# A change to a kernel

A Trainium2 kernel in raw Bass. Each change is traced through the code before it is run; then its result is given, and at the end why.

## The inputs

From the reference program:

~~~python
D_MODEL = 1024
BATCH = 1
SEQ = 256
DEPTH = 1
ATT_HEADS = 8
HEAD_DIM = 64
ATT_WIDTH = ATT_HEADS * HEAD_DIM
CONV_GROUPS = 8
CONV_WIDTH = D_MODEL - ATT_WIDTH
CONV_K = 3
FFN_CONV_K = 3
D_FF = 2816
Q_BLOCK = 128
RMS_EPS = 1e-6
IN_COLS = 3 * ATT_WIDTH + 3 * CONV_WIDTH + 2 * D_MODEL
IN_SPLITS = (ATT_WIDTH, 2 * ATT_WIDTH, 3 * ATT_WIDTH,
             3 * ATT_WIDTH + CONV_WIDTH, 3 * ATT_WIDTH + 2 * CONV_WIDTH,
             3 * ATT_WIDTH + 3 * CONV_WIDTH, 3 * ATT_WIDTH + 3 * CONV_WIDTH + D_MODEL)
GDN_HEADS = 8
GDN_DK = 128
GDN_DV = 128
GDN_CONV = 4
GDN_CHUNK = 64
FOX_HEADS = 8
FOX_DH = 128
FOX_BLOCK = 128
D_FF_2 = 4 * D_MODEL
EPS = 1e-6
GDN_QK_W = GDN_HEADS * GDN_DK
GDN_V_W = GDN_HEADS * GDN_DV
FOX_W = FOX_HEADS * FOX_DH
IN_SPLITS_2 = (GDN_QK_W, GDN_QK_W, GDN_V_W, GDN_V_W, GDN_HEADS, GDN_HEADS,
             FOX_W, FOX_W, FOX_W, FOX_HEADS, D_MODEL, D_MODEL)
N_IN = sum(IN_SPLITS_2)
_drawn_inputs = setup_inputs
def setup_inputs(seed=0):
    out = dict(first_inputs(seed))
    for name, value in second_inputs(seed + 1).items():
        if name != "x":
            out[name + "_2"] = value
    return out
def setup_inputs(seed=0):
    import zlib
    import numpy as np
    out = dict(_drawn_inputs(seed))
    spreads = {}
    factors = {'norm_mix_g_2': 7.848,
     'gdn_norm_g_2': 8.0,
     'fox_q_norm_g_2': 21.394,
     'fox_k_norm_g_2': 8.0,
     'norm_mlp_g_2': 16.811}
    for name, (base, spread) in spreads.items():
        noise = np.random.default_rng([zlib.crc32(name.encode()), seed]).standard_normal(out[name].shape)
        drawn = base * np.exp(spread * noise) if base else spread * noise
        out[name] = __import__('jax').numpy.asarray(drawn.astype(out[name].dtype))
    for name, factor in factors.items():
        out[name] = (out[name] * factor).astype(out[name].dtype)
    return out
~~~

## The kernel

This version passes the check below. Parts that the changes do not touch are left out, as marked.

~~~python
from contextlib import ExitStack
import concourse.bass as bass
from concourse import mybir
F32 = mybir.dt.float32
F32R = mybir.dt.float32r
ALU = mybir.AluOpType
ACT = mybir.ActivationFunctionType
AX = mybir.AxisListType.X
P = 128
T = 256
D = 1024
DC = D // P
NH = 8
DFF1 = 2816
FC1 = DFF1 // P
# ... lines 16 to 19 left out
NRAW = 3
NW = 3
AHEAD = 2
# ... lines 23 to 31 stand in the diff
EXP_LN = "natural_log_exp_and_others"
class Steps:
    def __init__(self, sem, *names):
        self.sem, self.names = sem, names
    def __call__(self, name, n=0):
        return self.sem, n * len(self.names) + self.names.index(name) + 1
class Side:
    def __init__(self):
        self.now = []
    def add(self, work):
        self.now.append(work)
    def tick(self):
        for work in list(self.now):
            if next(work, self) is self:
                self.now.remove(work)
# ... lines 47 to 67 left out
def pause(n):
    for _ in range(n):
        yield
def two_blocks(nc, x, norm_mix_pre, w_in, conv_mix_w, w_att_branch, w_conv_branch, w_out, norm_mix_post,
# ... lines 72 to 75 left out
    with ctx:
        base = 16640
        off = {"p": 0}
        def at(name, shape, o, dt=F32):
# ... lines 80 to 89 left out
        def steps(name, *names):
            return Steps(sem(name), *names)
        RAW = [fixed(f"raw{i}", [P, 2048]) for i in range(NRAW)]
        WH = [fixed(f"wh{i}", [P, 2048], F32R) for i in range(NW)]
        WL = [fixed(f"wl{i}", [P, 2048], F32R) for i in range(NW)]
# ... lines 95 to 97 left out
        ss = fixed("ss", [P, 4])
        rs = fixed("rs", [P, 4])
        factor = fixed("factor", [P, 2])
        XH = fixed("xh", [P, 8, T], F32R)
        XL = fixed("xl", [P, 8, T], F32R)
        XRES = fixed("xres", [P, 2, D])
        XS = fixed("xs", [P, 2, D])
        FG = fixed("fg", [P, 2, D])
# ... lines 106 to 120 left out
        CG = {"mix": 0, "ffn": 8, "mix2": 16, "mlp2": 24, "cmix": 32, "gn": 44, "fq": 45, "fk": 46,
# ... lines 122 to 145 left out
        m1H = reg("m1H", [P, 8, T], 0, F32R, place=STAYS)
        m1L = reg("m1L", [P, 8, T], 8, F32R, place=STAYS)
# ... lines 148 to 152 left out
        GN = reg("gn", [P, D], 52, place=STAYS)
# ... lines 154 to 196 left out
        sgb = [reg(f"sgb{i}", [P, 2, T], 76 + 2 * i, place=MOVES) for i in range(2)]
        f2H = reg("f2H", [P, FC2, T], 0, F32R, place=STAYS)
        f2L = reg("f2L", [P, FC2, T], 32, F32R, place=STAYS)
# ... lines 200 to 206 stand in the diff
            return PS[3 + 2 * a + h][:].rearrange("p (c t) -> p c t", c=4)
        def flat(ap):
            return ap.rearrange("p c t -> p (c t)")
# ... lines 210 to 223 left out
        ld_r, ld_rows, ld_hb, ld_gp, ld_gn, ld_gsw, stored = (
            sem(n) for n in ("ld_r", "ld_rows", "ld_hb", "ld_gp", "ld_gn", "ld_gsw", "stored"))
        N_ROWS = 14
        raw = [sem(f"raw_in{i}") for i in range(NRAW)]
        raw_rest = sem("raw_in_rest")
        hi = steps("w_hi", "half")
        lo = steps("w_lo", "half")
        lop = steps("w_lo_pool", "half")
        mm = steps("mm_end", "part")
# ... lines 233 to 236 left out
        nrs = steps("norm_rstd", "var", "pow")
        nsc = steps("norm_scaled", "lo", "up")
        ntr = steps("norm_turned", "turn")
        xth = steps("x_hi", "hi")
        xtl = steps("x_lo", "lo")
# ... lines 242 to 247 stand in the diff
        prs = steps("post_rstd", "var", "pow")
        px = steps("post_x", "x")
# ... lines 250 to 253 left out
        cva = steps("conv_act", "cc", "y0", "y1", "hi")
# ... lines 255 to 262 left out
        ymd = steps("y_att_dve", "m", "s", "lo")
        ymh = steps("y_att_hi", "hi")
# ... lines 265 to 267 left out
        fpr = steps("up_product", "pr")
# ... lines 269 to 341 left out
        units = []
        frees = []
# ... lines 344 to 406 left out
        NU = len(units)
# ... lines 408 to 410 left out
        def halves_of(u):
            kc = units[u][1]
            return (0, (kc + 1) // 2), ((kc + 1) // 2, kc)
        lo_at = {}
        n_lo = [0, 0]
        for u in range(NU):
            for h in range(2):
# ... lines 418 to 443 stand in the diff
            xv = x[0].rearrange("(a p) n -> p a n", p=P)
            chunks = "a (c p) -> (a c) p"
            def weights(u):
                src, s = units[u][0], u % NRAW
                if u >= NRAW:
                    e.wait_ge(*lo_at[u - NRAW, 0])
                    e.wait_ge(*lo_at[u - NRAW, 1])
                e.dma_start(tile_of(RAW, u), src).then_inc(raw[s], 16)
            for a in range(2):
                e.dma_start(XRES[:, a, :], xv[:, a, :]).then_inc(ld_x[a], 16)
            for k, signal in ((0, raw[0]), (4, raw_rest)):
                e.dma_start(tile_of(RAW, 0)[:, k:k + 4, :], units[0][0][:, k:k + 4, :]).then_inc(signal, 16)
# ... lines 456 to 469 left out
                            ).then_inc(ld_rows, 16)
            e.dma_start(R4[0:96, :], gdn_conv_w_2[0].rearrange(chunks, p=P)).then_inc(ld_rows, 16)
# ... lines 472 to 485 stand in the diff
                for a in range(2):
                    e.wait_ge(*fin("x", 2 * i + a))
                    e.dma_start(ov[:, a, 512 * i:512 * i + 512], XRES[:, a, 512 * i:512 * i + 512]).then_inc(stored, 16)
            e.wait_ge(stored, 64)
        def gpsimd(e):
            soon, side = Side(), Side()
# ... lines 492 to 545 left out
            def rstd(pows, a, total, summed):
                e.wait_ge(*summed)
                in_turn()
                signals(e.tensor_scalar(rs[:, a:a + 1], total, 1.0 / D, 1e-6, ALU.mult, ALU.add), pows)
                in_turn()
                signals(e.tensor_tensor(rs[:, 2 + a:3 + a], rs[:, a:a + 1], npow[:, 0:1], ALU.pow), pows)
            def low(u):
                k, kc = halves_of(u)[1]
                H, L, R = (tile_of(t, u)[:, k:kc, :] for t in (WH, WL, RAW))
                e.wait_ge(*hi("half", 2 * u + 1))
                in_turn()
                signals(e.tensor_tensor(L, R, H.bitcast(F32), ALU.subtract), lop)
# ... lines 558 to 560 left out
            def unit(u, at=None, begins=None):
                if u + AHEAD in POOL_HALF:
                    soon.add(later(lambda: low(u + AHEAD), 4))
                for t in range(1, ticks(u) + 1):
                    if t == at:
                        begins()
                    soon.tick()
                    side.tick()
            def part():
                for _ in range(4):
                    soon.tick()
                    side.tick()
# ... lines 573 to 589 left out
            def up_product(i):
                yield from pause(4)
                s = i % 2
                e.wait_ge(*fge("ge", i))
                in_turn()
                signals(e.tensor_tensor(ya[s][:], ya[s][:], yg[s][:], ALU.mult), fpr)
# ... lines 596 to 634 left out
            def o_norm(a):
# ... lines 636 to 638 left out
                signals(e.tensor_tensor(G_fac[:, a, :], G_os[:, a, :], npow[:, 0:8], ALU.pow), onP)
            constants()
            for a in range(2):
                rstd(nrs, a, ss[:, a:a + 1], nsq("sq", a))
            low(0)
            side.add(late_constants())
            for u in range(U_CV):
# ... lines 646 to 660 stand in the diff
                unit(u)
            for a in range(2):
                rstd(prs, a, ss[:, 2 + a:3 + a], pred("sum", 2 + a))
                e.wait_ge(*px("x", 2 + a))
                rstd(nrs, a, ss[:, a:a + 1], nsq("sq", 4 + a))
# ... lines 666 to 691 left out
        def vector(e):
            soon, side = Side(), Side()
            def low(u, h):
                k, kc = halves_of(u)[h]
                H, L, R = (tile_of(t, u)[:, k:kc, :] for t in (WH, WL, RAW))
                e.wait_ge(*hi("half", 2 * u + h))
                e.tensor_tensor(L, R, H.bitcast(F32), ALU.subtract).then_inc(lo.sem)
# ... lines 699 to 705 stand in the diff
            def unit(u, at=None, begins=None):
                if u == 0:
                    soon.add(later(lambda: (low(1, 0), low(1, 1)), 1))
                if u + AHEAD < NU:
                    soon.add(lows(u + AHEAD))
                for t in range(1, ticks(u) + 1):
                    if t == at:
                        begins()
                    soon.tick()
                    side.tick()
            def part(u=None):
                if u is not None:
                    soon.add(lows(u))
                for _ in range(4):
                    soon.tick()
                    side.tick()
            def copy(o, i):
                return e.tensor_copy(o, i)
            def mac(o, i, s, acc):
                return e.scalar_tensor_tensor(o, i, s, acc, ALU.mult, ALU.add)
            def end_of(u, part=1):
                e.wait_ge(*ended(u, part))
            def scaled(n, a):
                e.wait_ge(*nrs("pow", 2 * n + a))
                for k in (0, 512):
                    e.tensor_scalar(XS[:, a, k:k + 512], XRES[:, a, k:k + 512], rs[:, 2 + a:3 + a], None, ALU.mult
                                    ).then_inc(nsc.sem)
            def x_low(n, gcol, c):
                b = 3 + c // 2
                e.wait_ge(*xth("hi", 8 * turn_of(n) + (c | 1)))
                e.scalar_tensor_tensor(XL[:, c, :], PS[b][:, (c % 2) * 256:(c % 2 + 1) * 256], COLS[:, gcol + c:gcol + c + 1],
                                       XH[:, c, :].bitcast(F32), ALU.mult, ALU.subtract).then_inc(xtl.sem)
# ... lines 738 to 744 stand in the diff
                    e.tensor_reduce(ss[:, 2 + a:3 + a], gv_[:, 11, a, 0:2], AX, ALU.add).then_inc(pred.sem)
# ... lines 746 to 763 stand in the diff
                e.wait_ge(*gn("rest"))
                copy(COLS[:, 8:275], PS[7][:, 8:275]).then_inc(cols.sem)
# ... lines 766 to 779 left out
            def conv_mix(i):
# ... lines 781 to 784 left out
                for j in range(2):
                    e.wait_ge(*cva(f"y{j}", i))
                    mac(cvy[:, j, 1:T], pp[:, j, 0:T - 1], wc(j, 1), cvy[:, j, 1:T]).then_inc(cvd.sem)
                    e.wait_ge(*cvd(f"y1{j}", i))
                    mac(cvy[:, j, 2:T], pp[:, j, 0:T - 2], wc(j, 0), cvy[:, j, 2:T]).then_inc(cvd.sem)
            def conv_mix_low(i):
                yield from pause(2)
                e.wait_ge(*cva("hi", i))
                sl = slice(2 * i, 2 * i + 2)
                e.tensor_tensor(ycL[:, sl, :], cvy[:], ycH[:, sl, :].bitcast(F32), ALU.subtract).then_inc(cvd.sem)
            def y_att_low(i):
                sl = slice(2 * i, 2 * i + 2)
                e.wait_ge(*ymh("hi", i))
                e.tensor_tensor(m1L[:, sl, :], mt[i % 2][:], m1H[:, sl, :].bitcast(F32), ALU.subtract).then_inc(ymd.sem)
            def later(work, n):
                yield from pause(n)
                work()
            def up_conv(v):
                i = v // 2
                ps, dst, cbase = main_ps(U_UP + v), (ya, yg)[v % 2][i % 2], (CG["cfa"], CG["cfg"])[v % 2]
                for j in range(2):
                    for d in (1, 2):
                        c = cbase + FC1 * (2 - d) + 2 * i + j
                        e.wait_ge(*(fca("y1", v) if d == 1 else fcd(f"y1{j}", v)))
                        mac(dst[:, j, d:T], ps[:, j * 256:j * 256 + T - d], COLS[:, c:c + 1], dst[:, j, d:T]).then_inc(fcd.sem)
                    yield from pause(2)
            def f_low(i):
                yield from pause(10)
                sl = slice(2 * i, 2 * i + 2)
                e.wait_ge(*fhi("hi", i))
                e.tensor_tensor(fL[:, sl, :], ya[i % 2][:], fH[:, sl, :].bitcast(F32), ALU.subtract).then_inc(flo.sem)
            def small_weights_low():
                yield from pause(19)
                e.wait_ge(*gwh("hi"))
                e.tensor_tensor(gswL[:], gsw[:], gswH[:].bitcast(F32), ALU.subtract).then_inc(gwl.sem)
            def small():
# ... lines 821 to 823 left out
                copy(gst[:], ps[0:24, 0:256]).then_inc(sdv.sem)
                yield from pause(6)
                e.wait_ge(*spe("turn"))
                copy(gsm[:], ps[:, 256:304].rearrange("p (a n) -> p a n", a=2)).then_inc(sdv.sem)
# ... lines 828 to 853 left out
                copy(CX[:, 1, :], PS[4][0:NH, 256:512]).then_inc(sdv.sem)
# ... lines 855 to 857 left out
                copy(gv_[:, 2:5].rearrange("p n a h -> p (n a h)"), PS[5][:, 0:48]).then_inc(sdv.sem)
# ... lines 859 to 1035 left out
            def y_gdn_low(i):
                sl = slice(2 * i, 2 * i + 2)
                e.wait_ge(*ygh("hi", i))
# ... lines 1039 to 1045 left out
            copy(COLS[:, 0:8], PS[7][:, 0:8]).then_inc(cols.sem)
# ... lines 1047 to 1058 left out
            for i in range(2):
# ... lines 1060 to 1063 left out
                e.tensor_tensor(flat(pp[:]), main_ps(U_CV + 3 * i + 1), flat(ccs[:]), ALU.mult).then_inc(cvd.sem)
# ... lines 1065 to 1068 left out
                e.tensor_tensor(flat(cvy[:]), main_ps(U_CV + 3 * i + 2), flat(cvy[:]), ALU.mult).then_inc(cvd.sem)
# ... lines 1070 to 1079 left out
            for i in range(4):
# ... lines 1081 to 1085 left out
                if i >= 2:
                    e.wait_ge(*ymd("lo", i - 2))
                e.tensor_tensor(flat(m[:]), main_ps(U_YA + i), flat(sga[:, sl, :]), ALU.mult).then_inc(ymd.sem)
                e.wait_ge(*ymd("m", i))
                e.tensor_tensor(m[:], m[:], mcv[:, sl, :], ALU.add).then_inc(ymd.sem)
                if i < 3:
# ... lines 1092 to 1113 stand in the diff
                unit(v)
            u = U_DN + 5
            unit(u, 5, lambda: post(1, u, 0, 0))
            post(1, u, 0, 1)
            for v in range(U_DN + 6, AHEAD2[0]):
                unit(v)
            part(U_FQ - 1)
# ... lines 1121 to 1137 stand in the diff
            side.add(small())
            part(U_FQ + 4)
            side.add(fox_norm(1))
            part()
# ... lines 1142 to 1174 left out
            for i in range(4):
# ... lines 1176 to 1180 left out
                e.tensor_tensor(flat(v), main_ps(U_YG + i), flat(v), ALU.mult).then_inc(ygd.sem)
# ... lines 1182 to 1187 left out
            def out2(i, a):
                v = XRES[:, a, 512 * i:512 * i + 512]
                end_of(U_WO2 + 2 * i + 1, a)
                e.tensor_tensor(v, v, main_ps(U_WO2 + 2 * i + 1, a), ALU.add).then_inc(w2d.sem)
# ... lines 1192 to 1194 left out
            def last_factor(a):
                f = factor[:, a:a + 1]
                e.wait_ge(*nsq("sq", 6 + a))
                e.tensor_scalar(f, ss[:, a:a + 1], 1.0 / D, 1e-6, ALU.mult, ALU.add).then_inc(f3.sem)
# ... lines 1199 to 1201 left out
                e.tensor_tensor(f, f, rs[:, a:a + 1], ALU.mult).then_inc(f3.sem)
# ... lines 1203 to 1214 left out
            def final(i, a):
# ... lines 1216 to 1218 left out
                mac(v, main_ps(U_DN2 + 8 * i + 7, a), factor[:, a:a + 1], v).then_inc(fin.sem)
# ... lines 1220 to 1224 left out
        def scalar(e):
            soon, side = Side(), Side()
            def high(u, h):
                k, kc = halves_of(u)[h]
# ... lines 1229 to 1236 stand in the diff
            def second_high(u):
                yield
                high(u, 1)
            def unit(u, at=None, begins=None):
                if u == 0:
                    high(1, 0)
                    high(1, 1)
                if u + AHEAD < NU:
                    high(u + AHEAD, 0)
                    soon.add(second_high(u + AHEAD))
                for t in range(1, ticks(u) + 1):
                    if t == at:
                        begins()
                    soon.tick()
                    side.tick()
            def part(u=None):
                if u is not None:
                    high(u, 0)
                    soon.add(second_high(u))
                for _ in range(4):
                    soon.tick()
                    side.tick()
            def end_of(u, part=1):
                e.wait_ge(*ended(u, part))
            def copy(o, i, scale=1.0):
                return e.activation(o, i, ACT.Copy, scale=scale)
# ... lines 1263 to 1267 left out
            def squares(a, spare=XS):
                e.activation(spare[:, a, :], XRES[:, a, :], ACT.Square, accum_out=ss[:, a:a + 1]).then_inc(nsq.sem)
            def x_high(n, gcol, g):
                e.wait_ge(*ntr("turn", 4 * turn_of(n) + g))
# ... lines 1272 to 1274 left out
            def norm(n, gcol):
                for g in range(4):
                    x_high(n, gcol, g)
            def post(p, u, i, a):
                end_of(u, a)
                if p == 1:
# ... lines 1281 to 1288 stand in the diff
                z, O, o = PS[3 + 2 * s], PS[7], 64 * s
                me = att_act[s]
                for i in range(4):
                    yield
                    e.wait_ge(*att_pe[s]("z", i))
                    copy(zs[:], z[:, 0:384]).then_inc(me.sem)
# ... lines 1295 to 1305 left out
                    copy(oH[o:o + 64, i, :], O[o:o + 64, 0:256]).then_inc(me.sem)
                    yield from pause(2)
            def conv_mix_high(i):
                e.wait_ge(*cvd("cb", i))
                copy(ycH[:, 2 * i:2 * i + 2, :], cvy[:]).then_inc(cva.sem)
            def y_att_high(i):
                e.wait_ge(*ymd("s", i))
                copy(m1H[:, 2 * i:2 * i + 2, :], mt[i % 2][:]).then_inc(ymh.sem)
            def up_gelu(i):
# ... lines 1315 to 1319 left out
                copy(fH[:, 2 * i:2 * i + 2, :], ya[i % 2][:]).then_inc(fhi.sem)
            def small_weights_high():
                yield from pause(19)
                e.wait_ge(ld_gsw, 32)
                copy(gswH[:], gsw[:]).then_inc(gwh.sem)
# ... lines 1325 to 1493 left out
            def gate(u, dst, done, f=ACT.Sigmoid):
                end_of(u)
                e.activation(dst, main_ps(u).rearrange("p (c t) -> p c t", c=2), f).then_inc(done.sem)
# ... lines 1497 to 1513 left out
            def keep_half(u, a, dst, kept):
                end_of(u, a)
                copy(dst, main_ps(u, a)).then_inc(kept.sem)
# ... lines 1517 to 1521 left out
            for i in range(2):
# ... lines 1523 to 1526 left out
                copy(flat(ccs[:]), main_ps(U_CV + 3 * i)).then_inc(cva.sem)
# ... lines 1528 to 1530 left out
                if i:
                    e.wait_ge(*cvd("lo", i - 1))
# ... lines 1533 to 1548 left out
            for i in range(4):
                unit(U_YA + i)
                if i < 3:
# ... lines 1552 to 1572 stand in the diff
                    e.activation(dst[:, j, :], main_ps(U_UP + v)[:, j * 256:(j + 1) * 256], ACT.Identity,
# ... lines 1574 to 1579 stand in the diff
                side.add(fox_norm(n))
            for v in range(U_DN, U_DN + 5):
                unit(v)
            u = U_DN + 5
            unit(u, 5, lambda: post(1, u, 0, 0))
            post(1, u, 0, 1)
            for v in range(U_DN + 6, AHEAD2[0]):
                unit(v)
            part(U_FQ - 1)
            part(U_FQ)
            part()
            post(1, U_FQ - 1, 1, 0)
            e.wait_ge(*px("x", 2))
# ... lines 1593 to 1609 stand in the diff
            part()
            side.add(small())
            part(U_FQ + 4)
            keep_fqk(1)
            part()
# ... lines 1615 to 1690 left out
        def tensor(e):
            side = Side()
            def turn(o, i):
                return e.transpose(o, i, ident[:])
            def mul(o, l, r, start=True, stop=True):
                return e.matmul(o, l, r, start=start, stop=stop, skip_group_check=True)
            def unit(u, xh, xl, x_hi=None, x_lo=None, fresh=False, by_parts=False, from_norm=False, at=None, begins=None):
                _, kc, mode, bank, k0, first, done = units[u]
                half = (kc + 1) // 2
                H, L = tile_of(WH, u), tile_of(WL, u)
                every = 3 * 512 // COLUMNS[mode]
# ... lines 1702 to 1704 left out
                order = [(c, q, j) for c in range(2) for q, j in (late if fresh and c == 0 else passes)]
                if from_norm:
                    known = [q for q in range(kc) if by_parts and q < half]
                    order = [(c, q, j) for c in range(2) for q, j in passes if q in known]
# ... lines 1709 to 1715 left out
                ends = [max(n for n, (c, _, _) in enumerate(order) if c == part) for part in range(2)]
                begun = set()
                for n, (c, q, j) in enumerate(order):
# ... lines 1719 to 1721 left out
                    if opens and use >= MAIN and (c == 0 or mode == "A"):
                        e.wait_ge(*frees[use - MAIN])
                    if c == 0:
                        if q in (0, half) and j == 0:
                            e.wait_ge(*hi("half", 2 * u + (q > 0)))
                        if q in (0, half) and j == 2:
                            e.wait_ge(*lo_at[u, int(q > 0)])
# ... lines 1729 to 1738 left out
                    if n == ends[c]:
                        k.then_inc(mm.sem)
# ... lines 1741 to 1745 left out
            def part(u, a, xh, xl, x_hi, x_lo, at=None, begins=None):
                _, kc, _, bank, k0, first, done = units[u]
                half = kc // 2
                H, L = tile_of(WH, u), tile_of(WL, u)
                order = [(q, 0) for q in range(kc)] + [(q, 2) for q in range(half)]
                order += [(q, 1) for q in range(kc)] + [(q, 2) for q in range(half, kc)]
                for n, (q, j) in enumerate(order):
                    if first and n == 0:
                        e.wait_ge(*frees[bank + a - MAIN])
                    if a == 0 and q in (0, half):
                        if j == 0:
                            e.wait_ge(*hi("half", 2 * u + (q > 0)))
                        if j == 2:
                            e.wait_ge(*lo_at[u, int(q > 0)])
                    if j == 0:
                        e.wait_ge(*x_hi(a, k0 + q))
                    if j == 1:
                        e.wait_ge(*x_lo(a, k0 + q))
                    X, W = (xh, xl, xh)[j][:, k0 + q, a * P:(a + 1) * P], (H, H, L)[j][:, q, :]
                    ends = n == len(order) - 1
                    k = e.matmul(main_ps(u, a), X, W, start=first and n == 0, stop=done and ends, skip_group_check=True)
                    if ends:
                        k.then_inc(mm.sem)
                    if n % 3 == 2:
# ... lines 1770 to 1775 stand in the diff
            def settle(bank):
# ... lines 1777 to 1784 stand in the diff
                            e.wait_ge(*nsc(("lo", "up")[c // 4], 2 * n + a))
# ... lines 1786 to 1800 stand in the diff
                    k = turn(PS[3 + c // 2][:, (c % 2) * 256 + a * P:(c % 2) * 256 + (a + 1) * P], XS[:, a, c * P:(c + 1) * P])
                    if a and c % 2:
# ... lines 1803 to 1808 left out
            def x_of(n):
                r = 8 * turn_of(n)
                return dict(x_hi=lambda q: xth("hi", r + q), x_lo=lambda q: xtl("lo", r + q), from_norm=True, by_parts=n == 3)
# ... lines 1812 to 1849 left out
            def small():
                ps, ps4, ps5 = PS[3], PS[4], PS[5]
# ... lines 1852 to 1858 stand in the diff
                yield from pause(7)
                e.wait_ge(*sdv("gst"))
# ... lines 1861 to 2020 left out
            def o_turn():
                e.wait_ge(*onD("sc", 1))
                for i in range(4):
                    for j in range(2):
                        for a in range(2):
                            k = turn(PS[3 + i][:, j * 256 + a * P:j * 256 + (a + 1) * P], oSv[:, a, 2 * i + j, :])
                    k.then_inc(otp.sem)
# ... lines 2028 to 2034 stand in the diff
            side.add(rest_of_gains())
            for i in range(4):
                unit(U_QK + i, XH, XL, **(x_of(0) if i == 0 else {}))
            for u in range(U_V, U_CV):
                unit(u, XH, XL)
            for s in range(2):
                side.add(attention(s))
            for u in range(U_CV, U_GC):
                unit(u, XH, XL)
            for i in range(4):
                unit(U_GC + 2 * i, XH, XL)
                unit(U_GC + 2 * i + 1, ycH, ycL, lambda q: cva("hi", q // 2), lambda q: cvd("lo", q // 2))
            for i in range(4):
                unit(U_GA + i, XH, XL)
# ... lines 2049 to 2078 stand in the diff
                unit(U_FQ + n + 1, XH, XL, at=5, begins=lambda n=n: side.add(fox_norm(n)))
                side.add(fox_norm(n + 1))
            for s in range(2):
# ... lines 2082 to 2133 left out
~~~

## The check

Each version is built for the chip and then run in the instruction-level simulator with its race detector on. The run must end, and the outputs must be finite and agree with the reference within bounds. A version can fail by a data race, a semaphore race, a deadlock, NaN or inf, wrong values, a read of memory that it has not written, or a refusal by the build. The simulator fills memory that was never written with NaN and refuses most reads of bytes that still belong to an earlier tile.

## Change 1, to the kernel above

~~~diff
--- before.py
+++ after.py
@@ -23,9 +23,8 @@
 MAIN = 3
 STAYS, MOVES = 256, 192
 COLUMNS = {"A": 512, "B": 256}
-WARM = (12, 4, 12)
+WARM = 12
 POOL_HALF = frozenset([0, *range(26, 33), *range(78, 87)])
-LATE_LO = frozenset([33])
 LEVELS = (16, 32, 64)
 LAST = 2
 LO_, UP_ = slice(0, 64), slice(64, 128)
@@ -200,7 +199,7 @@
         rr = [reg(f"rr{i}", [P, 2, T], 64 + 2 * i, place=STAYS) for i in range(3)]
         PS = [ctx.enter_context(nc.psum_tensor(f"ps{i}", [P, 512], F32)) for i in range(8)]
         def turn_of(n):
-            return n - (n > 2)
+            return int(n > 0)
         def x2_part(t, a, h):
             return t[:, 4 * h:4 * h + 4, a * P:(a + 1) * P]
         def x2_ps(a, h):
@@ -242,6 +241,8 @@
         x2t = steps("x2_turned", "t")
         x2h = steps("x2_hi", "hi")
         x2l = steps("x2_lo", "lo")
+        upk = steps("up_first_kept", "k")
+        upt = steps("up_first_turned", "t")
         psq = steps("post_sq", "sq")
         pfg = steps("post_fg", "fg")
         pred = steps("post_sum", "sum")
@@ -418,26 +419,29 @@
                 by = int(h == 1 and u in POOL_HALF)
                 lo_at[u, h] = (lo, lop)[by]("half", n_lo[by])
                 n_lo[by] += 1
-        FIRST_X2 = range(U_FQ + 1, U_FQ + 4)
+        AHEAD1, BEHIND1 = range(U_UP - 2, U_UP), range(U_UP, U_UP + 2)
+        AHEAD2, BEHIND2 = range(U_FQ - 3, U_FQ), range(U_FQ, U_FQ + 3)
+        SPARE = (BEHIND1[1], BEHIND2[0])
+        home, behind = {}, {}
+        for u in range(NU):
+            home[u] = NW if u in SPARE else (u - sum(s < u for s in SPARE)) % NW
+            behind[u] = max((v for v in range(u) if home[v] == home[u]), default=None)
         def buffer_of(t, u):
-            if t is RAW:
-                return RAW[u % NRAW]
-            return t[NW] if u == U_FQ else t[(u - int(u > U_FQ)) % NW]
+            return RAW[u % NRAW] if t is RAW else t[home[u]]
         def tile_of(t, u):
             _, kc, mode = units[u][:3]
             return buffer_of(t, u)[:, 0:kc * COLUMNS[mode]].rearrange("p (k n) -> p k n", n=COLUMNS[mode])
         def ticks(u):
             return units[u][1] * COLUMNS[units[u][2]] // 256
-        AHEAD2, BEHIND2 = range(U_FQ - 3, U_FQ), range(U_FQ, U_FQ + 3)
         ends_at = {}
         for us in ([u] for u in range(NU)):
-            if us[0] in (AHEAD2[0], BEHIND2[0]):
-                us = range(us[0], us[0] + 3)
+            us = next((r for r in (AHEAD1, BEHIND1, AHEAD2, BEHIND2) if us[0] == r[0]), us)
             for a in range(2):
                 for u in us:
                     ends_at.setdefault((u, a), len(ends_at))
         def ended(u, part=1):
             return mm("part", ends_at[u, part])
+        FIRST_UP = (PS[7], PS[3])
         def main_ps(u, a=0):
             return PS[(units[u][3] + a) % MAIN][:]
         def sync(e):
@@ -472,14 +476,19 @@
             for i, v in enumerate((gdn_dt_bias_2, gdn_a_log_2, fox_f_bias_2)):
                 e.dma_start(hb[:, i, :], v[0].partition_broadcast(P)).then_inc(ld_hb, 16)
             e.dma_start(GP[:], norm_mix_post[0].partition_broadcast(P)).then_inc(ld_gp, 16)
-            for u in range(NRAW, U_UP + 3):
+            for u in range(NRAW, U_UP + 1):
+                weights(u)
+            e.wait_ge(*ymd("m", 3))
+            e.dma_start(GN[:], norm_ffn_pre[0].partition_broadcast(P)).then_inc(ld_gn, 16)
+            for u in range(U_UP + 1, U_UP + 5):
                 weights(u)
             e.wait_ge(*px("x", 1))
             e.dma_start(GP[:], norm_ffn_post[0].partition_broadcast(P)).then_inc(ld_gp, 16)
+            e.wait_ge(*nsc("up", 3))
             e.dma_start(GN[:], norm_mix_g_2[0].partition_broadcast(P)).then_inc(ld_gn, 16)
             e.dma_start(gsw[:, :, 0:16], w2[:, GSA:GSA + 16].rearrange("(k p) n -> p k n", p=P)).then_inc(ld_gsw, 16)
             e.dma_start(gsw[:, :, 16:24], w2[:, FFO:FFO + 8].rearrange("(k p) n -> p k n", p=P)).then_inc(ld_gsw, 16)
-            for u in range(U_UP + 3, NU):
+            for u in range(U_UP + 5, NU):
                 weights(u)
             ov = out[0].rearrange("(a p) n -> p a n", p=P)
             for i in range(2):
@@ -646,15 +655,16 @@
                 unit(u)
             for s in range(2):
                 side.add(attention(s))
-            for u in range(U_CV, U_UP):
+            for u in range(U_CV, AHEAD1[0]):
                 unit(u)
-            rstd(prs, 0, ss[:, 2:3], pred("sum", 0))
-            rstd(prs, 1, ss[:, 3:4], pred("sum", 1))
             for a in range(2):
+                rstd(prs, a, ss[:, 2 + a:3 + a], pred("sum", a))
                 e.wait_ge(*px("x", a))
                 rstd(nrs, a, ss[:, a:a + 1], nsq("sq", 2 + a))
-            for i in range(FC1):
+            for i in range(2, FC1):
                 unit(U_UP + i)
+                if i == 2:
+                    soon.add(up_product(0))
                 if i % 2:
                     soon.add(up_product(i // 2))
             for u in range(U_DN, AHEAD2[0]):
@@ -699,7 +709,7 @@
             def lows(u):
                 yield
                 low(u, 0)
-                if u in POOL_HALF or u in LATE_LO:
+                if u in POOL_HALF:
                     return
                 yield from pause(3)
                 low(u, 1)
@@ -738,7 +748,11 @@
             def norm(n, gcol):
                 for c in range(8):
                     x_low(n, gcol, c)
-            def post(p, u, i, a):
+            def post_ends(p, a):
+                e.wait_ge(*prs("pow", 2 * p + a))
+                e.wait_ge(*pfg("fg", 4 * p + 2 + a))
+                mac(XRES[:, a, :], FG[:, a, :], rs[:, 2 + a:3 + a], XRES[:, a, :]).then_inc(px.sem)
+            def post(p, u, i, a, ends=True):
                 ps = main_ps(u, a)
                 e.wait_ge(*psq("sq", 4 * p + 2 * i + a))
                 if i:
@@ -746,18 +760,16 @@
                 sl = slice(512 * i, 512 * i + 512)
                 e.wait_ge(ld_gp, 16 * (p + 1))
                 e.tensor_tensor(FG[:, a, sl], ps, GP[:, sl], ALU.mult).then_inc(pfg.sem)
-                if i:
-                    e.wait_ge(*prs("pow", 2 * p + a))
-                    e.wait_ge(*pfg("fg", 4 * p + 2 + a))
-                    mac(XRES[:, a, :], FG[:, a, :], rs[:, 2 + a:3 + a], XRES[:, a, :]).then_inc(px.sem)
-            def x2_scaled(a):
-                e.wait_ge(*nrs("pow", 4 + a))
-                e.wait_ge(ld_gn, 16)
+                if i and ends:
+                    post_ends(p, a)
+            def x2_scaled(n, a):
+                e.wait_ge(*nrs("pow", 2 * n + a))
+                e.wait_ge(ld_gn, 16 * n)
                 for k in (0, 512):
                     e.scalar_tensor_tensor(XS[:, a, k:k + 512], XRES[:, a, k:k + 512], rs[:, 2 + a:3 + a], GN[:, k:k + 512],
                                            ALU.mult, ALU.mult).then_inc(nsc.sem)
-            def x2_low(a, h):
-                e.wait_ge(*x2h("hi", 2 * a + h))
+            def x2_low(n, a, h):
+                e.wait_ge(*x2h("hi", 4 * (n - 1) + 2 * a + h))
                 e.tensor_tensor(x2_part(XL, a, h), x2_ps(a, h), x2_part(XH, a, h).bitcast(F32), ALU.subtract).then_inc(x2l.sem)
             def rest_of_cols():
                 yield from pause(17)
@@ -1092,22 +1104,34 @@
                     soon.add(later(lambda i=i: y_att_low(i), 2))
                 else:
                     y_att_low(i)
-            def first_post(i):
-                if i:
-                    low(U_UP + 1, 1)
-                post(0, U_WO + 2 * i + 1, i, 0)
-            for i in range(2):
-                u = U_WO + 2 * i + 1
-                unit(u - 1)
-                unit(u, 5, lambda i=i: first_post(i))
-                post(0, u, i, 1)
-            scaled(1, 0)
-            scaled(1, 1)
-            norm(1, CG["ffn"])
+            u = U_WO + 1
+            unit(u - 1)
+            unit(u, 5, lambda: post(0, u, 0, 0))
+            post(0, u, 0, 1)
+            part(BEHIND1[0])
+            part(BEHIND1[1])
+            post(0, AHEAD1[1], 1, 0)
+            x2_scaled(1, 0)
+            post(0, AHEAD1[1], 1, 1, ends=False)
+            x2_low(1, 0, 0)
+            post_ends(0, 1)
+            x2_low(1, 0, 1)
+            low(U_UP + 2, 0)
+            x2_scaled(1, 1)
+            low(U_UP + 2, 1)
+            x2_low(1, 1, 0)
+            x2_low(1, 1, 1)
             soon.add(small_weights_low())
-            for v in range(FC1):
-                unit(U_UP + v)
+            part()
+            part(U_UP + 3)
+            def first_up():
+                for v in range(2):
+                    soon.add(up_conv(v))
+            for v in range(2, FC1):
+                unit(U_UP + v, 4 if v == 2 else None, first_up)
                 soon.add(up_conv(v))
+                if v == 2:
+                    soon.add(f_low(0))
                 if v % 2:
                     soon.add(f_low(v // 2))
             for v in range(U_DN, U_DN + 5):
@@ -1121,17 +1145,17 @@
             part(U_FQ)
             part()
             post(1, U_FQ - 1, 1, 0)
-            x2_scaled(0)
+            x2_scaled(2, 0)
             low(U_FQ + 1, 0)
-            x2_low(0, 0)
-            x2_low(0, 1)
+            x2_low(2, 0, 0)
+            x2_low(2, 0, 1)
             post(1, U_FQ - 1, 1, 1)
             low(U_FQ + 1, 1)
             low(U_FQ + 2, 0)
-            x2_scaled(1)
+            x2_scaled(2, 1)
             low(U_FQ + 2, 1)
-            x2_low(1, 0)
-            x2_low(1, 1)
+            x2_low(2, 1, 0)
+            x2_low(2, 1, 1)
             side.add(fox_norm(0))
             part()
             part(U_FQ + 3)
@@ -1229,8 +1253,10 @@
                 s = u % NRAW
                 if h == 0:
                     e.wait_ge(raw[s], 16 * (u // NRAW + 1))
-                    if u >= NW and u != U_FQ:
-                        e.wait_ge(*ended(u - NW - int(u in FIRST_X2)))
+                    if behind[u] is not None:
+                        e.wait_ge(*ended(behind[u]))
+                    elif u == SPARE[0]:
+                        e.wait_ge(*ymd("lo", 3))
                 elif u == 0:
                     e.wait_ge(raw_rest, 16)
                 e.activation(tile_of(WH, u)[:, k:kc, :], tile_of(RAW, u)[:, k:kc, :], ACT.Copy).then_inc(hi.sem)
@@ -1281,8 +1307,8 @@
                     e.wait_ge(*px("x", 1))
                 e.activation(FG[:, a, 512 * i:512 * i + 512], main_ps(u, a), ACT.Square, accum_out=gv_[:, 11, a, i:i + 1]
                              ).then_inc(psq.sem)
-            def x2_high(a, h):
-                e.wait_ge(*x2t("t", 2 * a + h))
+            def x2_high(n, a, h):
+                e.wait_ge(*x2t("t", 4 * (n - 1) + 2 * a + h))
                 copy(x2_part(XH, a, h), x2_ps(a, h)).then_inc(x2h.sem)
             def attention(s):
                 zs, ex, _, d = (att[n][s] for n in range(4))
@@ -1552,21 +1578,35 @@
                     soon.add(later(lambda i=i: y_att_high(i), 0))
                 else:
                     y_att_high(i)
-            for i in range(2):
-                u = U_WO + 2 * i + 1
-                unit(u - 1)
-                unit(u, 5, lambda u=u, i=i: post(0, u, i, 0))
-                post(0, u, i, 1)
-            for a in range(2):
-                e.wait_ge(*px("x", a))
-                squares(a)
-            norm(1, CG["ffn"])
+            u = U_WO + 1
+            unit(u - 1)
+            unit(u, 5, lambda: post(0, u, 0, 0))
+            post(0, u, 0, 1)
+            part(BEHIND1[0])
+            part(BEHIND1[1])
+            post(0, AHEAD1[1], 1, 0)
+            e.wait_ge(*px("x", 0))
+            squares(0)
+            high(U_UP + 2, 0)
+            post(0, AHEAD1[1], 1, 1)
+            x2_high(1, 0, 0)
+            x2_high(1, 0, 1)
+            e.wait_ge(*px("x", 1))
+            squares(1)
+            high(U_UP + 2, 1)
+            x2_high(1, 1, 0)
+            x2_high(1, 1, 1)
+            def keep_first_up(a):
+                end_of(BEHIND1[1], a)
+                copy(XS[:, a, 0:512], FIRST_UP[a][:]).then_inc(upk.sem)
+            keep_first_up(0)
             soon.add(small_weights_high())
-            for v in range(FC1):
-                unit(U_UP + v)
+            part()
+            part(U_UP + 3)
+            keep_first_up(1)
+            def conv_begins(v):
                 i = v // 2
                 dst, cbase = (ya, yg)[v % 2][i % 2], (CG["cfa"], CG["cfg"])[v % 2] + 2 * FC1 + 2 * i
-                end_of(U_UP + v)
                 if i >= 2:
                     e.wait_ge(*(fpr("pr", i - 2) if v % 2 else flo("lo", i - 2)))
                 for j in range(2):
@@ -1574,6 +1614,14 @@
                                  scale=COLS[:, cbase + j:cbase + j + 1]).then_inc(fca.sem)
                 if v % 2:
                     soon.add(up_gelu(i))
+            def first_up():
+                e.wait_ge(*upt("t"))
+                conv_begins(0)
+                conv_begins(1)
+            for v in range(2, FC1):
+                unit(U_UP + v, 4 if v == 2 else None, first_up)
+                end_of(U_UP + v)
+                conv_begins(v)
             def keep_fqk(n):
                 a, sl = n % 2, slice(512 * (n % 4 // 2), 512 * (n % 4 // 2) + 512)
                 keep_half(U_FQ + (n | 1), a, (fqm, fkm)[n // 4][:, a, sl], fev)
@@ -1593,17 +1641,17 @@
             squares(0)
             high(U_FQ + 1, 0)
             high(U_FQ + 1, 1)
-            x2_high(0, 0)
+            x2_high(2, 0, 0)
             high(U_FQ + 2, 0)
-            x2_high(0, 1)
+            x2_high(2, 0, 1)
             post(1, U_FQ - 1, 1, 1)
             high(U_FQ + 2, 1)
             e.wait_ge(*px("x", 3))
             squares(1)
             high(U_FQ + 3, 0)
             keep_fqk(0)
-            x2_high(1, 0)
-            x2_high(1, 1)
+            x2_high(2, 1, 0)
+            x2_high(2, 1, 1)
             high(U_FQ + 3, 1)
             exp_ln_table()
             part()
@@ -1770,6 +1818,39 @@
                         side.tick()
                         if n // 3 + 1 == at:
                             begins()
+            def first_up(u, a, at=None, begins=None):
+                H, L = tile_of(WH, u), tile_of(WL, u)
+                o = FIRST_UP[a][:, 256 * (u - U_UP):256 * (u - U_UP) + 256]
+                order = [(q, j) for q in range(8) for j in (0, 2)] + [(q, 1) for q in range(8)]
+                for n, (q, j) in enumerate(order):
+                    if a == 0 and q % 4 == 0:
+                        if j == 0:
+                            e.wait_ge(*hi("half", 2 * u + q // 4))
+                        if j == 2:
+                            e.wait_ge(*lo_at[u, q // 4])
+                    if j == 0:
+                        e.wait_ge(*x2_hi(1, a, q))
+                    if j == 1:
+                        e.wait_ge(*x2_lo(1, a, q))
+                    k = e.matmul(o, (XH, XL, XH)[j][:, q, a * P:(a + 1) * P], (H, H, L)[j][:, q, :], start=n == 0, stop=n == 23,
+                                 skip_group_check=True)
+                    if n == 23:
+                        k.then_inc(mm.sem)
+                    if n % 6 == 5:
+                        side.tick()
+                        if n // 6 + 1 == at:
+                            begins()
+            def first_up_turn(a):
+                e.wait_ge(*upk("k", a))
+                for j in range(2):
+                    if a == 0:
+                        e.wait_ge(*frees[units[U_UP + j][3] - MAIN])
+                    for c in range(2):
+                        k = turn(main_ps(U_UP + j)[:, c * 256 + a * P:c * 256 + (a + 1) * P],
+                                 XS[:, a, j * 256 + c * P:j * 256 + (c + 1) * P])
+                if a:
+                    k.then_inc(upt.sem)
+                    settle(7)
             def warm(n):
                 for _ in range(n):
                     mul(PS[7][:, 0:P], ident[:], ident[:])
@@ -1777,8 +1858,6 @@
                 mul(PS[bank][:, 0:P], ident[0:64, :], ident[0:64, :])
             def norm(n):
                 for a in range(2):
-                    if a and n:
-                        warm(WARM[1])
                     for c in range(8):
                         b, j = 3 + c // 2, c % 2
                         if c in (0, 4):
@@ -1786,15 +1865,17 @@
                         k = turn(PS[b][:, j * 256 + a * P:j * 256 + (a + 1) * P], XS[:, a, c * P:(c + 1) * P])
                         if a and j:
                             k.then_inc(ntr.sem)
-            def x2_turn(a, h):
-                e.wait_ge(*nsc(("lo", "up")[h], 4 + a))
+            def x2_turn(n, a, h):
+                e.wait_ge(*nsc(("lo", "up")[h], 2 * n + a))
                 for c in range(4):
                     k = turn(x2_ps(a, h)[:, c, :], XS[:, a, (4 * h + c) * P:(4 * h + c + 1) * P])
                 k.then_inc(x2t.sem)
-            def x2_hi(a, q):
-                return x2h("hi", 2 * a + q // 4)
-            def x2_lo(a, q):
-                return x2l("lo", 2 * a + q // 4)
+            def x2_hi(n, a, q):
+                return x2h("hi", 4 * (n - 1) + 2 * a + q // 4)
+            def x2_lo(n, a, q):
+                return x2l("lo", 4 * (n - 1) + 2 * a + q // 4)
+            def x2_of():
+                return (lambda a, q: x2_hi(2, a, q)), (lambda a, q: x2_lo(2, a, q))
             def turns_of_out2(i, a):
                 e.wait_ge(*w2s("s", 2 * i + a))
                 for c in range(4 * i, 4 * i + 4):
@@ -1852,7 +1933,7 @@
                 e.wait_ge(*gwh("hi"))
                 e.wait_ge(*gwl("lo"))
                 for q in range(8):
-                    e.wait_ge(*x2_lo(1, q))
+                    e.wait_ge(*x2_lo(2, 1, q))
                     for j, (l, r) in enumerate(((gswH, XH), (gswL, XH), (gswH, XL))):
                         k = e.matmul(ps[0:24, 0:256], l[:, q, :], r[:, q, :], start=q == 0 and j == 0, stop=q == 7 and j == 2)
                 k.then_inc(spe.sem)
@@ -2028,7 +2109,7 @@
                 settle(7)
                 yield
             e.wait_ge(*cst("id"))
-            warm(WARM[2])
+            warm(WARM)
             e.wait_ge(ld_r, 16)
             e.transpose(PS[7][:, 0:8], R1[0:8, :], ident[0:8, 0:8]).then_inc(gn.sem)
             norm(0)
@@ -2049,30 +2130,37 @@
             for i in range(4):
                 unit(U_YA + i, oH, oL, lambda q: att_act[1]("oh", q), lambda q: att_dve[1]("ol", q))
             for i in range(4):
-                unit(U_WO + i, m1H, m1L, lambda q: ymh("hi", q // 2), lambda q: ymd("lo", q // 2), fresh=i < 2)
-            warm(WARM[0])
-            norm(1)
-            for v in range(FC1):
-                unit(U_UP + v, XH, XL, **(x_of(1) if v == 0 else {}))
-                if v == 0:
-                    settle(7)
+                if i < 2:
+                    unit(U_WO + i, m1H, m1L, lambda q: ymh("hi", q // 2), lambda q: ymd("lo", q // 2), fresh=True)
+            for a in range(2):
+                for u in AHEAD1:
+                    part(u, a, m1H, m1L, lambda a, q: ymh("hi", q // 2), lambda a, q: ymd("lo", q // 2))
+            x2_turn(1, 0, 0)
+            x2_turn(1, 0, 1)
+            first_up(BEHIND1[0], 0)
+            first_up(BEHIND1[1], 0, at=3, begins=lambda: x2_turn(1, 1, 0))
+            x2_turn(1, 1, 1)
+            first_up(BEHIND1[0], 1)
+            first_up(BEHIND1[1], 1, at=2, begins=lambda: first_up_turn(0))
+            for v in range(2, FC1):
+                unit(U_UP + v, XH, XL, at=2 if v == 2 else None, begins=lambda: first_up_turn(1))
             for u in range(U_DN, AHEAD2[0]):
                 unit(u, fH, fL, lambda q: fhi("hi", q // 2), lambda q: flo("lo", q // 2))
             for a in range(2):
                 for u in AHEAD2:
                     part(u, a, fH, fL, lambda a, q: fhi("hi", q // 2), lambda a, q: flo("lo", q // 2),
-                         at=3 if (u, a) == (U_FQ - 1, 1) else None, begins=lambda: x2_turn(0, 0))
-            x2_turn(0, 1)
-            part(U_FQ, 0, XH, XL, x2_hi, x2_lo)
-            part(U_FQ + 1, 0, XH, XL, x2_hi, x2_lo)
+                         at=3 if (u, a) == (U_FQ - 1, 1) else None, begins=lambda: x2_turn(2, 0, 0))
+            x2_turn(2, 0, 1)
+            part(U_FQ, 0, XH, XL, *x2_of())
+            part(U_FQ + 1, 0, XH, XL, *x2_of())
             side.add(fox_norm(0))
-            part(U_FQ + 2, 0, XH, XL, x2_hi, x2_lo, at=3, begins=lambda: x2_turn(1, 0))
-            x2_turn(1, 1)
-            part(U_FQ, 1, XH, XL, x2_hi, x2_lo)
+            part(U_FQ + 2, 0, XH, XL, *x2_of(), at=3, begins=lambda: x2_turn(2, 1, 0))
+            x2_turn(2, 1, 1)
+            part(U_FQ, 1, XH, XL, *x2_of())
             side.add(small())
-            part(U_FQ + 1, 1, XH, XL, x2_hi, x2_lo)
+            part(U_FQ + 1, 1, XH, XL, *x2_of())
             side.add(fox_norm(1))
-            part(U_FQ + 2, 1, XH, XL, x2_hi, x2_lo)
+            part(U_FQ + 2, 1, XH, XL, *x2_of())
             for n in range(2, 8, 2):
                 if n > 2:
                     unit(U_FQ + n, XH, XL)
~~~

### Trace

1. The hunks, in order.
- Constants: `WARM` becomes 12, `LATE_LO` is dropped, `POOL_HALF` is unchanged.
- `turn_of` is changed; new semaphores `upk` and `upt`.
- `home`/`behind` replace the fixed buffer formula, with `SPARE` sending two units to buffer 3; AHEAD1/BEHIND1 join the `mm_end` numbering; `FIRST_UP` is PS[7] and PS[3].
- Sync queue: GN is loaded twice, and the weight loads are split at U_UP+1 and U_UP+5.
- GpSimd: loop bounds change and the order of the `rstd` calls changes.
- Vector: `lows` loses LATE_LO, `post` is split, and the x2 steps gain `n`; the WO tail is rewritten with `part` and direct `low` calls.
- Scalar: a new wait in `high`, the tail in parts, and `keep_first_up` into XS.
- Tensor: `first_up`, `first_up_turn`, the x2 helpers with `n`, and a new tail.

2. Unit numbers. The old `LATE_LO = frozenset([33])` went with `low(U_UP + 1, 1)`, so U_UP = 32. The unit counts agree: QK 4, V 2 (512 columns by 8 chunks, in 2048-wide tiles), CV 6, GC 8, GA 4, YA 4, WO 4, in all 32. So U_WO = 28, AHEAD1 = 30, 31, BEHIND1 = 32, 33, and SPARE[0] = 33.

3. Weight buffers. `home`: 30→0, 31→1, 32→2, 33→3, 34→(34-1)%3 = 0, 35→1, 36→2. `behind[34]` = 30, `behind[35]` = 31, `behind[36]` = 32, and each `high(u, 0)` waits on `ended(behind[u])`. `low` waits on `hi`, which follows that wait, so WL is covered too. For 33 the wait is `ymd("lo", 3)`; the layout of buffer 3 is left out.

4. GN. The first load waits on `ymd("m", 3)`; which older tile sat there is left out. `x2_scaled(1, a)` waits for 16. The second load waits on `nsc("up", 3)`, the last increment of `x2_scaled(1, 1)`, so GN is no longer being read. `x2_scaled(2, a)` waits for 32. The counts hold.

5. Does Scalar issue its `high` halves in numeric order? `unit(28)` gives 30, `unit(29)` gives 31, `part(32)` gives both halves of 32 (the second on tick 2), `part(33)` both of 33, then `high(34, 0)` and `high(34, 1)` directly, then `part(35)`. `hi("half", 2u+h)` therefore names the right increment every time.

6. XS reuse. `keep_first_up(0)` overwrites XS[:, 0, 0:512] after `end_of(33, 0)`. The transposes that read that row stand earlier on TensorE, and the Trainium skill's TensorE page states that matmuls start and complete in program order. That write is ordered.

7. Who writes the second low half of each new unit? `lo_at` assigns h = 1 to `lop` when `u in POOL_HALF`. The members are 0, 26 to 32, then 78 to 86. Numbering `lop`: unit 0→1, 26→2, 27→3, 28→4, 29→5, 30→6, 31→7, 32→8, 78→9. So `lo_at[32, 1]` waits for `lop` to reach 8.

8. Who makes the eighth increment? On GpSimd, `low(0)` is direct; the others come from `unit(u)` by `if u + AHEAD in POOL_HALF: soon.add(later(lambda: low(u + AHEAD), 4))`. First trip of interest: `unit(24)` queues low(26). Middle: `unit(27)` queues low(29). The loop is now `for u in range(U_CV, AHEAD1[0])`, so its last trip is u = 29, which queues low(31). That runs after four pauses, on tick 5, within the unit's 8 ticks, and brings `lop` to 7.

The `unit` that would queue low(32) is `unit(30)`. The old loop reached 31 and ran it; the new one does not.

9. Does another printed line supply it? After the loop come two rounds of `rstd`, `px` and `nsq`, with no `low(32)`, then `for i in range(2, FC1): unit(U_UP + i)`. That starts at `unit(34)`, which tests 36. The next member, 78, needs `unit(76)` or a later call. On Vector, `lows(32)` does `low(32, 0)` and returns, because 32 is still in POOL_HALF; the direct calls in its WO tail are only for 34. GpSimd's `part()` takes no unit. Nothing supplies the half.

10. Who waits? TensorE's `first_up(BEHIND1[0], 0)` has u = 32, a = 0. At q = 4, j = 2 (n = 9) it runs `e.wait_ge(*lo_at[u, q // 4])`, that is `lop >= 8`, with `lop` at 7.

Could GpSimd reach low(78) meanwhile, and release it with the wrong half? Its second round needs `px("x", 1)` and `nsq("sq", 3)`, which Vector and Scalar can supply without unit 32's product. Then `soon.add(up_product(0))` runs in `unit(34)`; after four pauses it waits on `fge("ge", 0)`. That gelu follows `conv_begins(1)`, which comes after `e.wait_ge(*upt("t"))`. `upt` rises only in `first_up_turn(1)` on TensorE, after `first_up(32, 0)`. GpSimd therefore stops there, long before unit 76. The cycle is closed on every schedule.

The sync queue is held too: `weights(35)` waits on `lo_at[32, 1]`.

11. Remaining place: Vector's order of low halves. `part(33)` adds `lows(33)` and ticks four times: tick 1 the opening yield, tick 2 `low(33, 0)` and the first pause, ticks 3 and 4 the other pauses. `low(33, 1)` needs a fifth tick, which comes only in the `part()` after `x2_low(1, 1, 1)`. The direct `low(34, 0)` and `low(34, 1)` go before it.

With k for the count at `low(33, 0)`, `lo_at[33, 1]` is k+1, but that increment comes from `low(34, 0)`. TensorE would read the second half of WL for 33 before it is written, and `first_up(33, 1)` would race with the late write. This is a second fault, but `first_up(33, 0)` stands behind `first_up(32, 0)`.

12. Ranking. The missing `low(32)` on GpSimd is certain and stops TensorE before unit 33's misordered low half can be read. The forecast is a deadlock: TensorE waits on `w_lo_pool`, GpSimd on `fge`, Scalar on results of unit 33, and the sync queue on unit 32's half.

Verdict before the run: it deadlocks (chance of passing: 3 in 100).

### Result

The version deadlocked.

~~~text
DeadlockException: Deadlock detected!
simulate(): machine quiescent with 50 timeline(s) still parked — deadlock:
  core 0 I-2352: parked on SemWait { wait: SyncWait { sync_type: semaphore, id: 125, ant_name: Some("x2_hi"), wait_mode: sem_ge_imm, wait_value: Some(3), wait_reg: None }, receive_overhead_ns: 7 }
  core 0 I-291: parked on SemWait { wait: SyncWait { sync_type: semaphore, id: 115, ant_name: Some("w_lo_pool"), wait_mode: sem_ge_imm, wait_value: Some(8), wait_reg: None }, receive_overhead_ns: 0 }
  core 0 I-3907: parked on SemWait { wait: SyncWait { sync_type: semaphore, id: 155, ant_name: Some("up_gelu"), wait_mode: sem_ge_imm, wait_value: Some(1), wait_reg: None }, receive_overhead_ns: 8 }
[cut]
~~~

## Trying a fix

Steps 7 to 10 found the deadlock: I-291 is parked on `w_lo_pool` at 8, the count of `lo_at[32, 1]`, which GpSimd never raises. `up_gelu` at 1 and `x2_hi` at 3 fit the waits behind it; the message is cut. Step 11's `low(33, 1)` and the interleaved `up_conv(0)` and `up_conv(1)` are mended too.

~~~diff
--- before.py
+++ after.py
@@ -658,4 +658,5 @@
             for u in range(U_CV, AHEAD1[0]):
                 unit(u)
+            low(BEHIND1[0])
             for a in range(2):
                 rstd(prs, a, ss[:, 2 + a:3 + a], pred("sum", a))
@@ -1111,4 +1112,5 @@
             part(BEHIND1[0])
             part(BEHIND1[1])
+            part()
             post(0, AHEAD1[1], 1, 0)
             x2_scaled(1, 0)
@@ -1125,7 +1127,10 @@
             part()
             part(U_UP + 3)
+            def second_up_conv():
+                yield from pause(2)
+                yield from up_conv(1)
             def first_up():
-                for v in range(2):
-                    soon.add(up_conv(v))
+                soon.add(up_conv(0))
+                soon.add(second_up_conv())
             for v in range(2, FC1):
                 unit(U_UP + v, 4 if v == 2 else None, first_up)
~~~

GpSimd raises `lop` to 8 before its `rstd` waits; Scalar's `part(32)` supplies the input. Vector's extra `part()` runs `low(33, 1)` before `low(34, 0)`. Two pauses put all four increments of `up_conv(0)` before those of `up_conv(1)`, which otherwise waits for count 5 with 3 reached. It still ends before `up_conv(2)`. The main risk left is the hidden layout of buffer 3 and of GN, and the left-out lines of `up_gelu`. Chance of passing: 72 in 100.

The patched version failed with a data race.

~~~text
RaceCondition: Single-core race (core 0)
WRITE(gsw_120) without proper synchronization with prior op READ(wl3_123) which is PE instruction #1338, but this WRITE is only synchronized with PE instructions through #1298. The current op is SDMA packets on HWDGE queue of SP (qSPDynamicHW) engines 0,1,2,3,4,5,6,7,8,9,10,11,12,13,14,15 (#61 on engine 0).
Prior Instruction I-5832 :  PE Matmult out=[dt.float32@ps7_set+256:[[512, 128], [1, 256]]] in=[dt.float32r@wl3_123_set+1792:[[2048, 128], [1, 256]], dt.float32r@xh_64_set+1792:[[2048, 128], [1, 128]]] start_tensor_calc=False stop_tensor_calc=False tile_size=(128, 128) tile_position=(0, 0) 
[cut]
~~~

### A second try, on top of the first

The first faults are gone: unit 32's second half arrives and TensorE now reaches unit 33. The deadlock had hidden another fault. SP's DMA writes `gsw`, whose bytes overlap `wl3`, while PE instruction #1338 reads that buffer. Its output at `ps7` plus 256 and its last chunk at 1792 name `first_up(BEHIND1[1], 0)`. `SPARE` now puts unit 33 in buffer 3, yet the `gsw` loads follow only `nsc("up", 3)`. That count covers PE through #1298, and `x2_scaled(1, 1)` does not depend on unit 33. The message is cut. `first_up(BEHIND1[1], 1)` reads the same weights again, so SP must wait for unit 33's second part, `ended(BEHIND1[1])`. Both `gsw` loads need it; the GN load before them does not.

~~~diff
--- before.py
+++ after.py
@@ -487,4 +487,5 @@
             e.wait_ge(*nsc("up", 3))
             e.dma_start(GN[:], norm_mix_g_2[0].partition_broadcast(P)).then_inc(ld_gn, 16)
+            e.wait_ge(*ended(BEHIND1[1]))
             e.dma_start(gsw[:, :, 0:16], w2[:, GSA:GSA + 16].rearrange("(k p) n -> p k n", p=P)).then_inc(ld_gsw, 16)
             e.dma_start(gsw[:, :, 16:24], w2[:, FFO:FFO + 8].rearrange("(k p) n -> p k n", p=P)).then_inc(ld_gsw, 16)
~~~

The wait orders both `gsw` writes after every read of `wl3` for unit 33. No cycle follows: `weights(36)` is issued before it, and TensorE finishes unit 33 without `gsw` or unit 37. Scalar's wait on `ld_gsw` at 32 comes in unit 35, after `keep_first_up(1)` has seen unit 33 end. Other tiles in the left-out layout that share buffer 3, and the left-out part of `up_gelu`, remain the risk. Chance of passing: 77 in 100.

The patched version passed the check.

The run confirms a version that ends without race; nothing ran on a chip. The last patch cures the `gsw` race by making SP wait for unit 33's last reads, and gives up that load's overlap with them; separate bytes for `gsw` would cure this race too, if the left-out layout has room for them. No run tested the `up_conv` or `low(33, 1)` hunks alone; "count 5" rests on the left-out `fcd` names. "does not depend on unit 33" is false: on Vector its low halves come first; only its matmuls are not waited for. "follow only `nsc("up", 3)`" is too narrow: `weights(36)`, earlier on SP, also waits for both low halves of unit 33, and this does not wait for its matmuls either.

## Why change 1 failed

The deciding rule, from the code: each awaited increment needs one producer. In the kernel before the change, `range(U_CV, U_UP)` ran `unit(30)`, which queued unit 32's half.

The race on `gsw` has its own rule: a DMA may overwrite shared bytes only when it is ordered after every read of what they held. A count raised by another engine's work proves nothing of matmuls that neither this work nor anything ordered before it awaits, be it directly or through a later matmul or transpose. Before the change unit 33 used one of the three rotating buffers; only `U_FQ` used buffer 3, after the small weights had been read in unit order.

A chip would hang on the missing half too (not run): the Trainium skill's page on debugging hangs lists unsatisfiable semaphore waits as a cause.

The trace in hindsight. The forecast was right. Steps 7 to 9 and the wait on `lop` at 8 named in step 10 decided it.

Step 10 is false in "`soon.add(up_product(0))` runs in `unit(34)`": the add follows `unit(U_UP + i)` for i = 2, so the work runs in `unit(35)`, and its `fge` wait comes on tick 5. Step 12 is false in "Scalar on results of unit 33": Scalar stops earlier, in `x2_high(1, 1, 0)`, on `x2t` at 3, raised by the transposes that begin inside `first_up(33, 0)`.

Step 11's second fault recounts correctly, but its bad read was never reached; the patched version removes it with a `part()` before `post(0, AHEAD1[1], 1, 0)`. Step 2's unit counts lean partly on left-out lines. Step 3 left the layout of buffer 3 open, and there lay the race with `gsw` that the second run showed; the trace did not ask which later DMA writes those bytes. Nor did it look at the order of `up_conv(0)` and `up_conv(1)`.

To carry over. When a change shortens a loop whose trips prepare work for a later unit (`u + AHEAD`), list every unit the dropped trips prepared and find its new producer on each engine. Then check that increments on a counted semaphore still come in the order in which the waits number them. When a unit moves to another buffer, look for every write to the tiles that share its bytes, DMAs included.
